# A change to a kernel

A Trainium2 kernel in raw Bass. Each change is traced through the code before it is run; then its result is given, and at the end why.

## The inputs

From the reference program:

~~~python
D_MODEL = 2048
BATCH = 1
SEQ = 256
DEPTH = 1
HEAD_DIM = 128
N_ATTN_HEADS = 8
ATTN_WIDTH = N_ATTN_HEADS * HEAD_DIM
CONV_CHANNELS = D_MODEL - ATTN_WIDTH
CONV_GROUPS = 8
MIX_WIDTH = ATTN_WIDTH + CONV_CHANNELS
IN_COLS = 3 * ATTN_WIDTH + 2 * CONV_CHANNELS
MOBA_BLOCK = 256
MOBA_TOPK = 3
Q_CHUNK = 64
CONV_WIDTH = 31
D_FF = 4 * D_MODEL
RMS_EPS = 1e-6
LN_EPS = 1e-5
DEPTH_2 = 2
GRID_W = 64
CTX_LEN = 256
HALF_DIM = HEAD_DIM // 2
AXIS_FREQS = HEAD_DIM // 4
ROPE_THETA = 10000.0
N_HEADS_A = 8
N_KV_A = 2
N_HEADS_B = 8
N_KV_B = 2
G_A = N_HEADS_A // N_KV_A
G_B = N_HEADS_B // N_KV_B
Q_BLOCK = 128
WINDOW = 128
BAND = Q_BLOCK + 2 * WINDOW
ATTN_SCALE = HEAD_DIM ** -0.5
NEG_INF = -1e30
Q_W = (N_HEADS_A + N_HEADS_B) * HEAD_DIM
KV_A_W = N_KV_A * HEAD_DIM
KV_B_W = N_KV_B * HEAD_DIM
KV_W = 2 * KV_A_W + 2 * KV_B_W
ATTN_WIDTH_2 = Q_W
EVEN_IN = Q_W + KV_W + ATTN_WIDTH_2
POOL_WIDTH = D_MODEL
POOL_SIZES = (2, 4, 8, 16)
N_POOL_GROUPS = len(POOL_SIZES)
EPS = 1e-6
def setup_inputs(seed=0):
    out = dict(first_inputs(seed))
    for name, value in second_inputs(seed + 1).items():
        if name != "x":
            out[name + "_2"] = value
    return out
def setup_inputs(seed=0):
    import zlib
    import numpy as np
    out = dict(_drawn_inputs(seed))
    spreads = {}
    factors = {'g_mix_pre': 2.945,
     'b_glu': 3.598,
     'ln_conv_g': 3.406,
     'ln_conv_b': 4.214,
     'g_mix_post': 3.649,
     'g_ffn_pre': 4.186,
     'g_ffn_post': 4.714,
     'ev_mod_b_2': 3.235,
     'ev_pre_g_2': 5.105,
     'ev_post_g_2': 22.478,
     'ev_q_norm_2': 8.0,
     'ev_k_norm_2': 8.0,
     'ev_sink_2': 8.0,
     'od_mod_b_2': 4.494,
     'od_pre_g_2': 4.745,
     'od_post_g_2': 23.053,
     'od_pool_scale_2': 3.255}
    for name, (base, spread) in spreads.items():
        noise = np.random.default_rng([zlib.crc32(name.encode()), seed]).standard_normal(out[name].shape)
        drawn = base * np.exp(spread * noise) if base else spread * noise
        out[name] = __import__('jax').numpy.asarray(drawn.astype(out[name].dtype))
    for name, factor in factors.items():
        out[name] = (out[name] * factor).astype(out[name].dtype)
    return out
~~~

## The kernel

This version passes the check below. Parts that the changes do not touch are left out, as marked.

~~~python
import math
from contextlib import ExitStack
import numpy as np
import concourse.bass as bass
import concourse.mybir as mybir
F32 = mybir.dt.float32
F32R = mybir.dt.float32r
ACT = mybir.ActivationFunctionType
ALU = mybir.AluOpType
AX = mybir.AxisListType
P = 128
T = 256
TT = T // P
D = 2048
KT = D // P
BW = 512
NBLK = D // BW
STEPS = 8
KPS = KT // STEPS
SLOTS = 4
FT = BW // P
# ... lines 22 to 26 left out
SCALE = HD ** -0.5
RMS_EPS = 1e-6
LN_EPS = 1e-5
POOL_PAD = 16
POOL_SIZES = (2, 4, 8, 16)
# ... lines 32 to 38 left out
BLOCK, ACC = {}, {}
_b = _a = 0
for _name, _nb, _na in PRODUCTS:
    BLOCK[_name], ACC[_name] = _b, _a
# ... lines 43 to 52 left out
MOD_VECTORS = dict(MOD_UNITS)
# ... lines 54 to 67 left out
_c = 0
for _name, _n in COLS:
# ... lines 70 to 76 stand in the diff
def build_program(nc, io, out):
    weights = {n: io[n].rearrange("(t p) n -> p t n", p=P)
               for n in ("w_in", "w_out", "w_ff1", "w_ff2", "ev_w_in", "ev_w_out", "od_w_in", "od_w_out", "od_pool_w")}
# ... lines 80 to 82 left out
    with ExitStack() as ctx:
        def sb(name, shape, dt=F32):
            return ctx.enter_context(nc.sbuf_tensor(name, shape, dt))
        def sem(name):
            return ctx.enter_context(nc.semaphore(name))
        raw = sb("raw", [P, 4, 4, BW])
# ... lines 89 to 93 left out
        a_hi, a_lo = a_pair[:, 0], a_pair[:, 1]
# ... lines 95 to 102 left out
        silu_c = sb("silu_c", [P, 2, KT])
        neg_sink = sb("neg_sink", [P, HEADS])
        mod_part = sb("mod_part", [P, 2, 2 * P // 4])
        quad = sb("quad", [P, P // 4])
        mod_cols = sb("mod_cols", [P, 8, KT])
        root_one = sb("root_one", [P, 1])
# ... lines 109 to 115 stand in the diff
        soft = sb("soft", [P, 2, 8])
        ln_rstd = sb("ln_rstd", [P, T])
        EV_GATE, EV_SHIFT, EV_SHIFT_C, EV_SCALE, EV_SCALE_C, OD_SHIFT, OD_SCALE, OD_GATE = range(8)
        banks = ctx.enter_context(nc.psum_tensor("banks", [P, 8, 512], F32))
        aux = banks[:, 4:8, :]
# ... lines 121 to 137 left out
        Y = view(R0, TT, D)
        X = view(R1, TT, D)
# ... lines 140 to 171 left out
        CTX_PAIRS = ((0, 1, 2, 3), (4, 5, 6, 7))
# ... lines 173 to 179 left out
        mod_tmp = view(R2 + 2048, 4, T)
# ... lines 181 to 186 left out
        def col(name, i, n=1):
            c = COL[name]
            return cols[:, bass.ds(c + i, n)] if not isinstance(i, int) else cols[:, c + i:c + i + n]
# ... lines 190 to 194 left out
        raw_in = [sem(f"raw_in{q}") for q in range(4)]
# ... lines 196 to 202 left out
        mod_summed = sem("mod_summed")
        mod_cols_ready = sem("mod_cols_ready")
# ... lines 205 to 210 stand in the diff
        grow_in = sem("grow_in")
        table_in = sem("table_in")
        h_out = sem("h_out")
        silu_ready = sem("silu_ready")
        dve_self = sem("dve_self")
        ssq_ready = sem("ssq_ready")
        var_ready = sem("var_ready")
        std_ready = sem("std_ready")
        h_ready = sem("h_ready")
        scale_ready = sem("scale_ready")
        tr_done = sem("tr_done")
        norm_hi = sem("norm_hi")
        norm_tmp = sem("norm_tmp")
        rstd_row = sem("rstd_row")
        rstd_ready = sem("rstd_ready")
        a_ready = sem("a_ready")
# ... lines 227 to 280 left out
        out_done = sem("out_done")
        def span(i, n):
# ... lines 283 to 289 stand in the diff
        def _(sp):
            def gate_to_dram(i, vector):
# ... lines 292 to 297 left out
            def load_block(b, w, row_tile, column, quarters=range(4)):
                for q in quarters:
                    sp.wait_ge(split_done, 8 * b + 2 * q + 2)
                    sp.dma_start(raw[:, q], w[:, row_tile(4 * q), column]).then_inc(raw_in[q], 16)
            def rows(first=0):
                return lambda k: slice(first + k, first + k + 4)
            sp.dma_start(X[:, 0, :], io["x"][0:P, :]).then_inc(x_first[0], 16)
            for n in range(2):
# ... lines 306 to 315 stand in the diff
                    sp.dma_start(qk_gain[:, 1, :], io["k_norm"].partition_broadcast(P)).then_inc(const_in, 16)
                    sp.dma_start(table[:, 0:512], io["dist_neg"]).then_inc(table_in, 16)
# ... lines 318 to 320 left out
            W = weights["w_out"]
            for u, (column, quarter) in enumerate(OUT_UNITS):
                sp.wait_ge(split_done, 8 * BLOCK["out"] + (2 * u + 2 if u < 4 else 8 + UNIT_ENDS[u - 4]))
                sp.dma_start(raw[:, u % 4], W[:, 4 * quarter:4 * quarter + 4, BW * column:BW * (column + 1)]
                             ).then_inc(raw_in[u % 4], 16)
# ... lines 326 to 443 left out
        @block.scalar
        def _(act):
# ... lines 446 to 452 stand in the diff
            def run_ahead(b):
                split_hi(b, range(4, 8))
                split_hi(b + 1, range(4))
# ... lines 456 to 460 left out
            def sums_of_squares(src, product, tiles=range(TT)):
                for tt in tiles:
                    nc.scalar.activation(product[:, tt, :], src[:, tt, :], ACT.Square, accum_out=norm_s[:, tt:tt + 1]).then_inc(ssq_ready, 1)
            def load_root():
                nc.scalar.activation(root_one[:], ones[:, 0:1], ACT.Sqrt)
            def root(n):
                act.wait_ge(var_ready, n + 1)
                nc.scalar.activation(norm_s[:, 4:6], norm_s[:, 2:4], ACT.Sqrt).then_inc(std_ready, 1)
            def norm_scaled(m, scale, hi, pairs):
                for j in pairs:
# ... lines 471 to 476 stand in the diff
                    for k in (2 * j, 2 * j + 1):
                        if j % 2:
# ... lines 479 to 490 stand in the diff
                act.wait_ge(a_ready, KT * 3 + (2 * j - 2 if j > 1 else 0))
                for k in (2 * j, 2 * j + 1):
                    nc.scalar.activation(mod_tmp[:, k % 4, :], norm_bank(3, k), ACT.Identity, bias=mod_cols[:, EV_SHIFT_C, k:k + 1],
                                         scale=mod_cols[:, EV_SCALE_C, k:k + 1]).then_inc(norm_tmp, 1)
                act.wait_ge(norm_tmp, NORM_TMP0[3] + 2 * j + 2)
                nc.scalar.activation(b_hi[:, 2 * j:2 * j + 2, :], mod_tmp[:, 2 * j % 4:2 * j % 4 + 2, :], ACT.Copy).then_inc(norm_hi, 2)
# ... lines 497 to 505 left out
            def residual_squares(columns):
                for c in columns:
                    for tt in range(TT):
                        act.wait_ge(h_ready, TT * c + tt + 1)
# ... lines 510 to 513 left out
            for n in range(2 * TT):
                tt, part = n // 2, slice(D // 2, D // 2 + BW) if n % 2 else slice(0, D // 2)
                act.wait_ge(x_first[max(n - 1, 0)], 16)
# ... lines 517 to 530 stand in the diff
                    split_hi(b, range(4, 8))
# ... lines 532 to 534 left out
                for f in range(FT):
                    e = nc.scalar.activation(sig[:, f, :], acc[0][:, T * f:T * (f + 1)], ACT.Sigmoid,
                                             bias=col("b_glu", 8 + 4 * i + f))
# ... lines 538 to 540 left out
            def qkv_read(n):
                half, part = n // 3, n % 3
                block_done(QKV + n)
                a2 = acc[n % 2][:, :]
                if part < 2:
                    e = nc.scalar.activation(qk_T[:, HEADS * part + FT * half:HEADS * part + FT * (half + 1), :],
                                             a2.rearrange("p (f t) -> p f t", f=FT), ACT.Copy)
                else:
                    e = nc.scalar.activation(v_tok1[:, :, BW * half:BW * (half + 1)], a2.rearrange("p (t n) -> p t n", t=TT), ACT.Copy)
                e.then_inc(acc_free, 1)
# ... lines 551 to 553 left out
            def ahead1(steps):
                for f in steps:
                    if not 24 <= f < 56:
                        split_hi(QKV + 3 + f // STEPS, [f % STEPS])
                        continue
                    unit, half = OUT_STEPS[f - 24]
                    act.wait_ge(step_done, 8 * BLOCK["out"] + f - 24 + 1)
                    act.wait_ge(raw_in[unit % 4], 16 * (BLOCK["out"] + unit // 4 + 1))
                    nc.scalar.activation(w_hi[:, f % SLOTS], raw[:, unit % 4, KPS * half:KPS * half + KPS, :],
                                         ACT.Copy).then_inc(hi_ready, 1)
# ... lines 564 to 570 left out
            def head_slot1(m):
# ... lines 572 to 575 left out
                if m < HEADS:
                    act.wait_ge(neg_max, m + 1)
                    for tt in range(TT):
                        e = nc.scalar.activation(prob1[:, p, tt, :], score1[p][:, T * tt:T * (tt + 1)], ACT.Exp,
                                                 bias=soft[:, p, 2 + tt:3 + tt], scale=SCALE, accum_out=soft[:, p, 4 + tt:5 + tt])
                    e.then_inc(exp_done, 1)
                    act.wait_ge(inv_ready, m + 1)
                    for tt in range(TT):
                        nc.scalar.activation(prob1[:, p, tt, :], prob1[:, p, tt, :], ACT.Copy,
                                             scale=soft[:, p, tt:tt + 1]).then_inc(prob_ready, 1)
# ... lines 586 to 594 stand in the diff
                head_slot1(m)
            ahead1([32])
# ... lines 597 to 606 left out
            for k in range(CONV_TILES + 1):
                if k < CONV_TILES:
                    nc.scalar.activation(conv_sq[:, k, :], conv_y[:, k, :], ACT.Silu, bias=col("ln_b", k),
                                         scale=col("ln_g", k)).then_inc(conv_sq_ready, 1)
# ... lines 611 to 676 left out
            for n in range(NBLK):
# ... lines 678 to 683 left out
                for tt in range(TT):
# ... lines 685 to 689 left out
                    if n == NBLK - 1:
                        act.wait_ge(ff_squared, TT * n + tt + 1)
# ... lines 692 to 701 stand in the diff
                pair_modulated(m, scale, shift, a_hi, [5, 6])
                split_hi(block, [6])
                pair_modulated(m, scale, shift, a_hi, [7])
                split_hi(block, [7])
            first_pairs(2, b + 1, mod_cols[:, EV_SCALE, :], mod_cols[:, EV_SHIFT, :])
            def q_block(b, par, n):
                block_done(b)
                nc.scalar.activation(q_sb[n % 2], acc[par][:, :], ACT.Copy).then_inc(acc_free, 1)
# ... lines 710 to 730 left out
            for n in range(3):
                b = BLOCK["evq"] + n
                pairs = CTX_PAIRS[n] if n < 2 else ()
# ... lines 734 to 828 left out
            for n in range(4):
# ... lines 830 to 847 left out
                row_block("evo", n, (n + 1) % 2)
# ... lines 849 to 856 stand in the diff
                nc.scalar.activation(b_hi[:, FT * g:FT * (g + 1), :], pooled, ACT.Copy).then_inc(u_hi, 1)
# ... lines 858 to 907 left out
        def _(dve):
            chain = [0]
            def link(ins):
                chain[0] += 1
                ins.then_inc(dve_self, 1)
                dve.wait_ge(dve_self, chain[0])
            def split_lo(b, steps):
                for s in steps:
                    dve.wait_ge(hi_ready, 8 * b + s + 1)
                    nc.vector.tensor_tensor(w_lo[:, s % SLOTS], raw[:, s // 2, KPS * (s % 2):KPS * (s % 2) + KPS, :],
                                            w_hi[:, s % SLOTS].bitcast(F32), ALU.subtract).then_inc(split_done, 1)
            def run_ahead(b, between=None):
                for m in range(4):
                    split_lo(b + (m >= 2), (4, 5) if m == 0 else (6, 7) if m == 1 else (0, 1) if m == 2 else (2, 3))
                    if between:
                        between(m)
# ... lines 924 to 947 left out
            def halves(unit, h0, n):
                for h in range(h0, h0 + n):
                    mod_step(unit, h // 2, h % 2)
            def three(unit, kt0):
                return lambda m: halves(unit, 2 * kt0 + (0, 2, 3, 5)[m], (2, 1, 2, 1)[m])
            def each(unit, h0, counts):
                return lambda m: halves(unit, h0 + sum(counts[:m]), counts[m])
# ... lines 955 to 972 left out
            ff_temp = [table[:], table[:]]
# ... lines 974 to 979 left out
            def mean_eps(n, total, result, meanwhile=None):
                nc.vector.tensor_scalar(norm_s[:, 2:4], total, 1.0 / D, RMS_EPS, ALU.mult, ALU.add).then_inc(var_ready, 1)
                if meanwhile:
                    meanwhile()
                dve.wait_ge(std_ready, n + 1)
                link(nc.vector.reciprocal(result, norm_s[:, 4:6]))
            def token_diagonals():
                for tt in range(TT):
                    nc.vector.tensor_scalar(token_diag[:, tt, :], ident[:], norm_s[:, 6 + tt:7 + tt], None,
# ... lines 989 to 996 stand in the diff
                for j in pairs:
                    tmp = mod_tmp[:, 2 * j % 4:2 * j % 4 + 2, :]
                    dve.wait_ge(norm_hi, KT * m + 2 * j + 2)
                    if j % 2:
                        if j > 1:
                            dve.wait_ge(a_ready, KT * m + 2 * j - 2)
                        for k in range(2):
                            n = 2 * j + k
                            e = nc.vector.tensor_scalar(tmp[:, k, :], norm_bank(m, n), scale[:, n:n + 1], shift[:, n:n + 1],
                                                        ALU.mult, ALU.add)
# ... lines 1007 to 1017 stand in the diff
                add_to_residual([3])
                pairs(2)
# ... lines 1020 to 1034 left out
            dve.sem_inc(head_out, 2)
            for tt in range(TT):
                part = slice(D // 2 + BW, D)
# ... lines 1038 to 1041 left out
            dve.wait_ge(ssq_ready, 2 * TT)
            link(nc.vector.tensor_reduce(norm_s[:, 0:2], ssq_part[:, :, 0:3], AX.X, ALU.add))
# ... lines 1044 to 1060 stand in the diff
                    pair, t, c = o // (2 * TAPS), o % (2 * TAPS) // 2, o % 2
                    ct = 2 * pair + c
                    src, y, w = conv_in[:, ct, t:t + T], conv_y[:, ct, :], col("w_dw", TAPS * ct + t)
                    if t == 0:
                        e = nc.vector.tensor_scalar(y, src, w, col("b_dw", ct), ALU.mult, ALU.add)
                    else:
                        dve.wait_ge(conv_tap, o - 1)
                        e = nc.vector.scalar_tensor_tensor(y, src, w, y, ALU.mult, ALU.add)
                    e.then_inc(conv_tap, 1)
                tap_now[0] += n
            for i in range(2):
# ... lines 1072 to 1083 stand in the diff
                    e = nc.vector.scalar_tensor_tensor(conv_in[:, FT * i + f, PAD:HPAD], acc[1][:, T * f:T * (f + 1)],
                                                       col("b_glu", FT * i + f), sig[:, f, :], ALU.add, ALU.mult)
# ... lines 1086 to 1091 left out
            def ahead1(f):
                if not 24 <= f < 56:
                    split_lo(QKV + 3 + f // STEPS, [f % STEPS])
                    return
                unit, half = OUT_STEPS[f - 24]
                dve.wait_ge(hi_ready, 8 * BLOCK["out"] + f - 24 + 1)
                nc.vector.tensor_tensor(w_lo[:, f % SLOTS], raw[:, unit % 4, KPS * half:KPS * half + KPS, :],
                                        w_hi[:, f % SLOTS].bitcast(F32), ALU.subtract).then_inc(split_done, 1)
# ... lines 1100 to 1112 left out
            def head_slot1(m):
# ... lines 1114 to 1116 left out
                if m < HEADS:
                    dve.wait_ge(exp_done, m + 1)
                    nc.vector.reciprocal(soft[:, p, 0:2], soft[:, p, 4:6]).then_inc(inv_ready, 1)
                if m < HEADS - 1:
                    softmax1(m + 1)
# ... lines 1122 to 1128 stand in the diff
                    if m < 7:
                        conv_taps((CONV_TILES * TAPS - tap_now[0]) // (7 - m))
# ... lines 1131 to 1136 left out
            nc.vector.tensor_scalar(ln_rstd[:], ln_mean, 1.0 / 1024, None, ALU.mult).then_inc(ln_centre, 1)
            dve.wait_ge(ln_centre, 1)
            nc.vector.tensor_tensor(conv_y, conv_y, ln_rstd[:].unsqueeze(1).to_broadcast([P, CONV_TILES, T]),
                                    ALU.subtract).then_inc(ln_centre, 1)
# ... lines 1141 to 1151 stand in the diff
            dve.wait_ge(conv_sq_ready, 2)
            link(nc.vector.reciprocal(ln_rstd[:], ln_rstd[:]))
            nc.vector.tensor_tensor(conv_y, conv_y, ln_rstd[:].unsqueeze(1).to_broadcast([P, CONV_TILES, T]),
                                    ALU.mult).then_inc(ln_act, 1)
            ahead1(36)
            for k in range(CONV_TILES):
                dve.wait_ge(conv_hi, k + 1)
                nc.vector.tensor_tensor(b_lo[:, HEADS + k, :], conv_sq[:, k, :], b_hi[:, HEADS + k, :].bitcast(F32),
                                        ALU.subtract).then_inc(conv_ready, 1)
                if k in (0, 2, 5):
                    ahead1({0: 37, 2: 38, 5: 39}[k])
            def gained(squares, i, source, each_tile=None, tiles=range(TT)):
                for tt in tiles:
                    dve.wait_ge(y_squared, squares + tt + 1)
# ... lines 1166 to 1171 left out
            dve.wait_ge(grow_in, 16)
            for i in range(3):
# ... lines 1174 to 1185 stand in the diff
                for c in columns:
                    for tt in range(TT):
# ... lines 1188 to 1193 stand in the diff
            xy_count = [0]
            def gained_products(i, tiles=range(TT)):
                for tt in tiles:
                    part = slice(BW * i, BW * (i + 1))
                    xy_count[0] += 1
                    if xy_count[0] > TT:
# ... lines 1200 to 1217 stand in the diff
            gain = col("g_ffn_pre", 0, KT)
            add_to_residual(range(2))
# ... lines 1220 to 1223 left out
            split_lo(BLOCK["ff"], [3])
            add_to_residual([3])
# ... lines 1226 to 1232 stand in the diff
            split_lo(BLOCK["ff"], [5])
            norm_scaled(1, gain, a_hi, a_lo, range(6, 8))
            split_lo(BLOCK["ff"], (6, 7))
            def spread(p, start, end, total, hidden=1, outer=1):
                weight = lambda places: sum(hidden if q // 8 % 8 < 4 else outer for q in places)
                done = lambda q: total * weight(range(start, q)) // weight(range(start, end))
                return done(p), done(p + 1) - done(p)
            def ff_mods(n):
                def turn(unit, part, sums_before, temp, p, start):
                    first, count = spread(p, start, start + 5 * MOD_VECTORS[unit], 4 * MOD_VECTORS[unit])
                    if count:
# ... lines 1244 to 1264 stand in the diff
                                                col("ev_post_g", 0, KT), ALU.mult).then_inc(gate_cols, 1)
                    if p == 132:
# ... lines 1267 to 1314 left out
            def last_add(n, tiles=range(TT)):
                for tt in tiles:
# ... lines 1317 to 1320 left out
                    part = ff_sum[:, tt, BW * n:BW * (n + 1)]
                    nc.vector.tensor_tensor(part, part, outer_acc(FF_GROUPS - 1, n)[:, BW * tt:BW * (tt + 1)],
                                            ALU.add).then_inc(ff_tile, 1)
            def ff_gained(n, tiles=range(TT)):
                for tt in tiles:
                    dve.wait_ge(ff_squared, TT * n + tt + 1)
                    part = ff_sum[:, tt, BW * n:BW * (n + 1)]
# ... lines 1328 to 1332 left out
            for n in range(NBLK):
                each_ahead(BLOCK["ff"] + 28 + n, ff_beside(FF_GROUPS - 1, 4 + n), 8 if n < NBLK - 1 else 6)
                if n < NBLK - 1:
                    last_add(n)
                    dve.wait_ge(ff_tile, TT * (n + 1))
                    dve.sem_inc(acc_free, 1)
# ... lines 1339 to 1344 left out
            last_add(NBLK - 1, [1])
            dve.wait_ge(ff_tile, TT * NBLK)
# ... lines 1347 to 1353 stand in the diff
                dve.wait_ge(q_sq, m + 1)
                link(nc.vector.tensor_reduce(head_s[:, 0:8], rope_t[0].rearrange("p (h d) -> p h d", h=8), AX.X, ALU.add))
                nc.vector.tensor_scalar(head_s[:, 0:8], head_s[:, 0:8], 1.0 / HD, RMS_EPS, ALU.mult, ALU.add).then_inc(head_var, 1)
# ... lines 1357 to 1377 left out
            for n in range(3):
                b = BLOCK["evq"] + n
                pairs = CTX_PAIRS[n] if n < 2 else ()
# ... lines 1381 to 1477 left out
            for n in range(4):
# ... lines 1479 to 1481 left out
                if n < NBLK - 1:
                    gained(2 * (NBLK + n), n, acc[(n + 1) % 2], gained_tile)
                    dve.wait_ge(gained_tile, TT * (NBLK + n + 1))
                    dve.sem_inc(acc_free, 1)
# ... lines 1486 to 1488 left out
                gained_products(NBLK - 1, [tt])
            last_tile(0)
# ... lines 1491 to 1497 stand in the diff
            nc.vector.memset(u_pad, 0.0).then_inc(u_zero, 1)
            def pool_windows(g):
                size = POOL_SIZES[g]
                bufs = (win_a, win_b)
                def add(level):
                    w, out_of = 2 ** (level + 1), 8 - 2 ** level
                    lo, hi = POOL_PAD - out_of, POOL_PAD + T + out_of
# ... lines 1505 to 1511 left out
                def part(m):
# ... lines 1513 to 1521 left out
                    if m == 2:
                        mean = bufs[(levels - 1) % 2][:, :, POOL_PAD:POOL_PAD + T]
                        link(nc.vector.tensor_tensor(mean, mean, inv_cnt[:, g, :].unsqueeze(1).to_broadcast([P, FT, T]), ALU.mult))
                        nc.vector.tensor_tensor(pooled, mean, u_pad[:, :, POOL_PAD:POOL_PAD + T], ALU.subtract).then_inc(u_pooled, 1)
                    if m == 3:
                        dve.wait_ge(u_hi, g + 1)
                        nc.vector.tensor_tensor(b_lo[:, FT * g:FT * (g + 1), :], pooled, b_hi[:, FT * g:FT * (g + 1), :].bitcast(F32),
                                                ALU.subtract).then_inc(u_ready, 1)
                return part
            def gate_sum(n):
# ... lines 1532 to 1538 stand in the diff
                    if windows:
                        windows(m)
                    if n > 4 and m == 0:
                        gate_sum(n - 5)
                    each("od_gate", 10 + sum(sum(c) for c in gate_steps[:n]), gate_steps[n])(m)
# ... lines 1544 to 1551 stand in the diff
            b = BLOCK["pool"]
            for g in range(4):
                if g == 0:
                    gate_sum(3)
                if g == 3:
                    mod_out(4, [(OD_GATE, col("od_mod_b", 2 * KT, KT))])
                    nc.vector.tensor_tensor(mod_cols[:, OD_GATE, :], mod_cols[:, OD_GATE, :], col("od_post_g", 0, KT),
                                            ALU.mult).then_inc(gate_cols, 1)
# ... lines 1560 to 1584 left out
        def _(pe):
# ... lines 1586 to 1642 left out
            def product(b, a, out, form, hi, lo, ready=None, per=1, base=0, beside=None, by_tile=False):
                pe.wait_ge(acc_free, a + 1)
                for s in range(STEPS):
# ... lines 1646 to 1651 left out
                    if ready is not None:
                        pe.wait_ge(ready, base + (KPS * s + KPS - 1) // per + 1)
                    pe.wait_ge(split_done, 8 * b + s + 9)
                    form(b, s, out, hi, lo).then_inc(step_done, 1)
                    if beside:
                        beside(s)
            def transposes(m, src, groups=range(KT // 2)):
# ... lines 1659 to 1673 stand in the diff
                            tile = src[:, tt, P * (2 * j + k):P * (2 * j + k + 1)]
# ... lines 1675 to 1678 left out
                    e.then_inc(tr_done, 1)
# ... lines 1680 to 1682 left out
            def norm_product(m, b, a, form, lead):
                keep_warm(WARM[m])
                transposes(m, X, range(lead))
                pe.wait_ge(acc_free, a + 1)
                for s in range(STEPS):
                    pe.wait_ge(a_ready, KT * m + KPS * s + KPS)
                    pe.wait_ge(split_done, 8 * b + s + 9)
                    (wide_step(b, s, a_pair, wide_acc[0]) if form is wide_step
# ... lines 1691 to 1696 stand in the diff
                            e = nc.tensor.matmul(aux[:, 0, P * tt:P * (tt + 1)], ones[:], token_diag[:, tt, :], start=True, stop=True)
                        e.then_inc(rstd_row, 1)
            def sum_mod(unit, vectors, u):
# ... lines 1700 to 1703 left out
                for v in range(vectors):
                    parts = mod_part[:, v, :].rearrange("p (k c) -> p c k", c=4)
                    for c in range(4):
                        e = nc.tensor.matmul(aux[32 * c:32 * (c + 1), 3, KT * v:KT * (v + 1)], quad[:], parts[:, c, :],
                                             start=True, stop=True)
# ... lines 1709 to 1715 stand in the diff
            for n in range(1, 4):
                product(BLOCK["u"] + n, ACC["u"] + n, acc[n % 2], step_feature, a_hi, a_lo)
            def qkv_step(n, s):
# ... lines 1719 to 1723 left out
                form(b, s, acc[n % 2][:, :], a_hi, a_lo).then_inc(step_done, 1)
# ... lines 1725 to 1844 left out
            for n in range(4):
                def ctx_beside(s):
                    if n < 3 and s in (1, 3, 5, 6):
                        transposes(3, Y, [CTX_PAIRS[n - 1][(s + 1) // 2 - 1 if s < 6 else 3]])
                if n:
# ... lines 1850 to 1856 stand in the diff
                x_acc, ctx_acc = kv_acc[m]
                pe.wait_ge(acc_free, ACC["evkv"] + 1 + m)
                for s in range(STEPS):
# ... lines 1860 to 1863 left out
                    step_tokens(b, s, ctx_acc, b_hi, b_lo).then_inc(step_done, 1)
# ... lines 1865 to 1919 left out
            for n in range(4):
                product(BLOCK["evo"] + n, ACC["evo"] + n, acc[(n + 1) % 2], step_tokens, b_hi, b_lo, z_ready, FT, 0,
                        by_tile=n == 3)
# ... lines 1923 to 1929 stand in the diff
                for par in range(2):
# ... lines 1931 to 1944 left out
def shape_constants():
# ... lines 1946 to 1956 left out
    count = [np.clip(pos + w // 2, 0, T) - np.clip(pos - w // 2, 0, T) for w in POOL_SIZES]
# ... lines 1958 to 1967 left out
def kernel(**inputs):
# ... lines 1969 to 1996 left out
    io = {n[3:]: nc.dram_tensor(n, v.shape, mybir.dt.from_np(v.dtype), kind="ExternalInput").ap() for n, v in arrays.items()}
# ... lines 1998 to 2001 left out
~~~

## The check

Each version is built for the chip and then run in the instruction-level simulator with its race detector on. The run must end, and the outputs must be finite and agree with the reference within bounds. A version can fail by a data race, a semaphore race, a deadlock, NaN or inf, wrong values, a read of memory that it has not written, or a refusal by the build. The simulator fills memory that was never written with NaN and refuses most reads of bytes that still belong to an earlier tile. The race detector takes semaphore waits and drains, with what follows from them, as order. Queue order serves between TensorE's matmuls and transposes, except in the row-tile case below; on another engine it does not order a compute instruction's write after an earlier compute instruction's read, whatever the distance. It also counts as data races, when nothing orders them, two engines on one PSUM bank and 32-partition quadrant, reads included; two matmuls from different row tiles of one tiling mode into one bank and quadrant; and two Pool instructions in which different Q7 cores both read or both write the same 16 partitions, the cores being counted from each operand's start partition. A wait on an engine's compute instruction covers its earlier compute instructions. Most reads of SBUF or PSUM bytes last written under another tensor's name are refused, padding included.

## Change 1, to the kernel above

~~~diff
--- before.py
+++ after.py
@@ -70,7 +70,7 @@
     COL[_name] = _c
     _c += _n
 NCOLS = _c
-NORM_TMP0 = {2: 0, 3: KT // 2, 4: KT // 2 + KT}
+NORM_TMP0 = {2: 0, 3: KT // 2 - 2, 4: KT // 2 - 2 + KT}
 R0, R1, R2, R3, SCRATCH = 0, 4096, 8192, 10240, 11264
 HPAD = T + PAD
 UPAD = T + 2 * POOL_PAD
@@ -109,7 +109,7 @@
         ssq_part = sb("ssq_part", [P, TT, NBLK])
         yy_part = sb("yy_part", [P, TT, NBLK])
         xy_part = sb("xy_part", [P, TT, NBLK])
-        sums = sb("sums", [P, 4, TT])
+        sums = sb("sums", [P, 5, TT])
         resid_s = sb("resid_s", [P, TT])
         norm_s = sb("norm_s", [P, 8])
         head_s = sb("head_s", [P, 16])
@@ -205,6 +205,9 @@
         const_in = sem("const_in")
         ident_in = sem("ident_in")
         cols_in = sem("cols_in")
+        raw_first = sem("raw_first")
+        head_cols = sem("head_cols")
+        pair_tmp = sem("pair_tmp")
         x_first = [sem(f"x_first{i}") for i in range(3)]
         tile_done = sem("tile_done")
         x_in = sem("x_in")
@@ -283,7 +286,7 @@
             return slice(i, i + n) if isinstance(i, int) else bass.ds(i, n)
         def norm_bank(m, k):
             j = k // 2
-            return aux[:, 2 + j % 2 if m == 3 else j % 4, T * (k % 2):T * (k % 2) + T]
+            return aux[:, 2 + j % 2 if m == 3 else 3 if k == 1 else j % 4, T * (k % 2):T * (k % 2) + T]
         block = ctx.enter_context(nc.Block())
         HEAD1, HEAD2 = 0, HEADS
         @block.sync
@@ -306,10 +309,12 @@
                 half = slice(D // 2 * n, D // 2 * (n + 1))
                 sp.dma_start(X[:, 1, half], io["x"][P:2 * P, half]).then_inc(x_first[1 + n], 16)
             sp.dma_start(ident[:], io["ident"]).then_inc(ident_in, 16)
+            W = weights["w_in"]
+            sp.dma_start(raw[:, 0, 0:KPS], W[:, 0:KPS, 4096:4096 + BW]).then_inc(raw_first, 16)
             sp.dma_start(cols[:], io["cols"]).then_inc(cols_in, 16)
-            W = weights["w_in"]
+            sp.dma_start(raw[:, 0, KPS:2 * KPS], W[:, KPS:2 * KPS, 4096:4096 + BW]).then_inc(raw_in[0], 16)
             for n, c0 in enumerate((4096, 3072, 4096 + BW, 3072 + BW)):
-                load_block(BLOCK["u"] + n, W, rows(), slice(c0, c0 + BW))
+                load_block(BLOCK["u"] + n, W, rows(), slice(c0, c0 + BW), range(0 if n else 1, 4))
                 if n == 0:
                     sp.dma_start(quad[:], io["quad"]).then_inc(const_in, 16)
                     sp.dma_start(qk_gain[:, 0, :], io["q_norm"].partition_broadcast(P)).then_inc(const_in, 16)
@@ -446,7 +451,7 @@
             def split_hi(b, steps):
                 for s in steps:
                     act.wait_ge(step_done, 8 * b + s + 1)
-                    if s % 2 == 0:
+                    if s % 2 == 0 and (s or not isinstance(b, int) or b):
                         act.wait_ge(raw_in[s // 2], 16 * (b + 1))
                     nc.scalar.activation(w_hi[:, s % SLOTS], raw[:, s // 2, KPS * (s % 2):KPS * (s % 2) + KPS, :],
                                          ACT.Copy).then_inc(hi_ready, 1)
@@ -471,6 +476,14 @@
                     act.wait_ge(tr_done, KT // 2 * m + j + 1)
                     for k in (2 * j, 2 * j + 1):
                         nc.scalar.activation(hi[:, k, :], norm_bank(m, k), ACT.Copy, scale=scale[:, k:k + 1]).then_inc(norm_hi, 1)
+            def first_column(m, scale, shift, hi):
+                act.wait_ge(tr_done, KT // 2 * m + 1)
+                if m > 2:
+                    act.wait_ge(a_ready, KT * m)
+                nc.scalar.activation(mod_tmp[:, 0, :], norm_bank(m, 0), ACT.Identity, bias=shift[:, 0:1],
+                                     scale=scale[:, 0:1]).then_inc(pair_tmp, 1)
+                act.wait_ge(pair_tmp, m - 1)
+                nc.scalar.activation(hi[:, 0, :], mod_tmp[:, 0, :], ACT.Copy).then_inc(pair_tmp, 1)
             def pair_modulated(m, scale, shift, hi, pairs):
                 for j in pairs:
                     act.wait_ge(tr_done, KT // 2 * m + j + 1)
@@ -479,12 +492,11 @@
                             nc.scalar.activation(hi[:, k, :], norm_bank(m, k), ACT.Identity, bias=shift[:, k:k + 1],
                                                  scale=scale[:, k:k + 1]).then_inc(norm_hi, 1)
                         else:
-                            if m > 2 or k > 3:
-                                act.wait_ge(a_ready, KT * m + 2 * j - 2)
+                            act.wait_ge(a_ready, KT * m + 2 * j - 2)
                             nc.scalar.activation(mod_tmp[:, k % 4, :], norm_bank(m, k), ACT.Identity, bias=shift[:, k:k + 1],
                                                  scale=scale[:, k:k + 1]).then_inc(norm_tmp, 1)
                     if j % 2 == 0:
-                        act.wait_ge(norm_tmp, NORM_TMP0[m] + j + 2)
+                        act.wait_ge(norm_tmp, NORM_TMP0[m] + j)
                         nc.scalar.activation(hi[:, 2 * j:2 * j + 2, :], mod_tmp[:, 2 * j % 4:2 * j % 4 + 2, :], ACT.Copy).then_inc(norm_hi, 2)
             def ctx_pair(j):
                 act.wait_ge(tr_done, KT // 2 * 3 + j + 1)
@@ -517,14 +529,18 @@
                 nc.scalar.activation(Y[:, tt, part], X[:, tt, part], ACT.Square,
                                      accum_out=ssq_part[:, tt, n % 2:n % 2 + 1]).then_inc(ssq_ready, 1)
             root(0)
+            act.wait_ge(raw_first, 16)
+            split_hi(0, [0])
             act.wait_ge(cols_in, 16)
             gain = col("g_mix_pre", 0, KT)
-            split_hi(0, [0])
             for j in range(KT // 2):
                 norm_scaled(0, gain, a_hi, [j])
                 if j:
+                    if j == 1:
+                        act.wait_ge(raw_in[0], 16)
                     split_hi(0, [j])
-            nc.scalar.activation(silu_c[:].rearrange("p a k -> p (a k)"), col("c", 0, 2 * KT), ACT.Silu).then_inc(silu_ready, 1)
+                if j == 4:
+                    nc.scalar.activation(silu_c[:].rearrange("p a k -> p (a k)"), col("c", 0, 2 * KT), ACT.Silu).then_inc(silu_ready, 1)
             for i in range(2):
                 b = BLOCK["u"] + 2 * i
                 if i:
@@ -586,9 +602,10 @@
                 if m >= 2:
                     head_read1(m - 2)
                 if m < 4:
-                    ahead1(range(6 * m + 4, 6 * m + 10))
-                    if m:
-                        qkv_read(2 + m)
+                    for k in range(6):
+                        ahead1([6 * m + 4 + k])
+                        if m and k == 2 * m - 1:
+                            qkv_read(2 + m)
                 elif m < HEADS:
                     ahead1([24 + m])
             for m in range(HEADS):
@@ -692,10 +709,12 @@
                         if tt == TT - 1:
                             root(3)
                         gained_squares(0, n, [tt])
-            split_hi(b + 1, (2, 3))
+            split_hi(b + 1, [2])
             root(4)
+            split_hi(b + 1, [3])
             def first_pairs(m, block, scale, shift):
-                pair_modulated(m, scale, shift, a_hi, range(4))
+                first_column(m, scale, shift, a_hi)
+                pair_modulated(m, scale, shift, a_hi, range(1, 4))
                 split_hi(block, [4])
                 pair_modulated(m, scale, shift, a_hi, [4])
                 split_hi(block, [5])
@@ -849,8 +868,9 @@
                 if n:
                     act.wait_ge(y_squared, TT * (NBLK + n + 1))
                     gained_squares(1, n - 1)
-            split_hi(b + 1, (2, 3))
+            split_hi(b + 1, [2])
             root(7)
+            split_hi(b + 1, [3])
             first_pairs(4, b + 1, mod_cols[:, OD_SCALE, :], mod_cols[:, OD_SHIFT, :])
             def u_round(g):
                 act.wait_ge(u_pooled, g + 1)
@@ -989,8 +1009,8 @@
                                             ALU.mult).then_inc(scale_ready, 1)
             def norm_scaled(m, scale, hi, lo, pairs):
                 for j in pairs:
-                    dve.wait_ge(norm_hi, KT * m + 2 * j + 2)
                     for k in (2 * j, 2 * j + 1):
+                        dve.wait_ge(norm_hi, KT * m + (k + 1 if j == 0 else 2 * j + 2))
                         nc.vector.scalar_tensor_tensor(lo[:, k, :], norm_bank(m, k), scale[:, k:k + 1],
                                                        hi[:, k, :].bitcast(F32), ALU.mult, ALU.subtract).then_inc(a_ready, 1)
             def pair_modulated(m, scale, shift, hi, lo, pairs):
@@ -1007,11 +1027,19 @@
                         link(e)
                     nc.vector.tensor_tensor(lo[:, 2 * j:2 * j + 2, :], tmp, hi[:, 2 * j:2 * j + 2, :].bitcast(F32),
                                             ALU.subtract).then_inc(a_ready, 2)
+            def first_pair(m, scale, shift, hi, lo):
+                dve.wait_ge(tr_done, KT // 2 * m + 1)
+                link(nc.vector.tensor_scalar(mod_tmp[:, 1, :], norm_bank(m, 1), scale[:, 1:2], shift[:, 1:2], ALU.mult, ALU.add))
+                link(nc.vector.tensor_copy(hi[:, 1, :], mod_tmp[:, 1, :]))
+                dve.sem_inc(norm_hi, 2)
+                dve.wait_ge(pair_tmp, m)
+                nc.vector.tensor_tensor(lo[:, 0:2, :], mod_tmp[:, 0:2, :], hi[:, 0:2, :].bitcast(F32), ALU.subtract).then_inc(a_ready, 2)
             def first_pairs(m, block, scale, shift):
                 def pairs(*js):
                     pair_modulated(m, scale, shift, a_hi, a_lo, js)
+                head_residual(1)
+                first_pair(m, scale, shift, a_hi, a_lo)
                 add_to_residual([1])
-                pairs(0)
                 add_to_residual([2])
                 pairs(1)
                 split_lo(block, [2])
@@ -1044,17 +1072,20 @@
             dve.wait_ge(ident_in, 16)
             mean_eps(0, norm_s[:, 0:2], norm_s[:, 6:8])
             token_diagonals()
+            split_lo(0, [0])
             dve.wait_ge(cols_in, 16)
             gain = col("g_mix_pre", 0, KT)
-            split_lo(0, [0])
             for j in range(KT // 2):
                 norm_scaled(0, gain, a_hi, a_lo, [j])
                 if j:
                     split_lo(0, [j])
+                if j in (5, 7):
+                    if j == 5:
+                        dve.wait_ge(silu_ready, 1)
+                    halves("ev_gate", (j - 5) // 2, 1)
             dve.wait_ge(const_in, 48)
             nc.vector.tensor_scalar(neg_sink[:], col("sink", 0, HEADS), -1.0, None, ALU.mult)
             link(nc.vector.memset(conv_in[:, :, 0:PAD], 0.0))
-            dve.wait_ge(silu_ready, 1)
             tap_now = [0]
             def conv_taps(n):
                 for o in range(tap_now[0], min(tap_now[0] + n, CONV_TILES * TAPS)):
@@ -1072,12 +1103,12 @@
                 b = BLOCK["u"] + 2 * i
                 if i == 0:
                     split_lo(b + 1, (0, 1))
-                    halves("ev_gate", 0, 2)
+                    halves("ev_gate", 2, 1)
                     split_lo(b + 1, (2, 3))
-                    halves("ev_gate", 2, 2)
+                    halves("ev_gate", 3, 1)
                 else:
                     run_ahead(b, lambda m: conv_taps(7 + m % 2))
-                run_ahead(b + 1, each("ev_gate", 4, (2, 2, 2, 2)) if i == 0 else lambda m: conv_taps(7 + m % 2))
+                run_ahead(b + 1, each("ev_gate", 4, (1, 1, 1, 1)) if i == 0 else lambda m: conv_taps(7 + m % 2))
                 block_done(b + 1)
                 dve.wait_ge(acc_free, 2 + ACC["u"] + 2 * i + 1)
                 for f in range(FT):
@@ -1122,7 +1153,7 @@
                 if m < 4:
                     for k in range(6):
                         ahead1(6 * m + k + 4)
-                        conv_taps(4 if k else 3)
+                        conv_taps(3 if k == 0 or m == 3 else 4)
                         if k == 2 and m >= 2:
                             head_low1(m - 2)
                 else:
@@ -1141,11 +1172,11 @@
             ahead1(31)
             ahead1(32)
             head_low1(HEADS - 2)
-            halves("ev_gate", 12, 1)
+            halves("ev_gate", 8, 1)
             ahead1(33)
             head_low1(HEADS - 1)
             ahead1(34)
-            halves("ev_gate", 13, 2)
+            halves("ev_gate", 9, 2)
             ahead1(35)
             dve.wait_ge(ln_sum, 2)
             nc.vector.tensor_scalar(ln_rstd[:], ln_var, 1.0 / 1024, LN_EPS, ALU.mult, ALU.add).then_inc(ln_act, 1)
@@ -1174,12 +1205,12 @@
                 for f in range(40 + 4 * i, 44 + 4 * i):
                     ahead1(f)
                     if f % 2:
-                        halves("ev_gate", 15 + 2 * i + f % 4 // 2, 1)
+                        halves("ev_gate", 11 + 2 * i + f % 4 // 2, 1)
                 gained(2 * i, i, out_acc[i])
             for f in range(52, 58):
                 ahead1(f)
                 if f < 56:
-                    halves("ev_gate", 21 + f - 52, 1)
+                    halves("ev_gate", 17 + f - 52, 1)
             gained(6, 3, out_acc[3], None, [0])
             dve.wait_ge(y_squared, TT * NBLK)
             def add_to_residual(columns=range(NBLK)):
@@ -1188,6 +1219,12 @@
                         part = slice(BW * c, BW * (c + 1))
                         nc.vector.scalar_tensor_tensor(X[:, tt, part], Y[:, tt, part], resid_s[:, tt:tt + 1], X[:, tt, part],
                                                        ALU.mult, ALU.add).then_inc(h_ready, 1)
+            def head_residual(second):
+                for tt in range(TT):
+                    part = slice(T * second, T * (second + 1))
+                    e = nc.vector.scalar_tensor_tensor(X[:, tt, part], Y[:, tt, part], resid_s[:, tt:tt + 1], X[:, tt, part],
+                                                       ALU.mult, ALU.add)
+                    e.then_inc(h_ready if second else head_cols, 1)
             def post_scale(n, meanwhile=None):
                 link(nc.vector.tensor_reduce(norm_s[:, 0:2], ssq_part[:], AX.X, ALU.add))
                 mean_eps(n, norm_s[:, 0:2], resid_s[:], meanwhile)
@@ -1200,18 +1237,24 @@
                         dve.wait_ge(xy_done, xy_count[0] - TT)
                     nc.vector.scalar_tensor_tensor(xy_junk[:, tt, :], Y[:, tt, part], 1.0, X[:, tt, part], ALU.mult, ALU.mult,
                                                    accum_out=xy_part[:, tt, i:i + 1]).then_inc(xy_done, 1)
-            def residual_sums(n, squares, meanwhile):
+            def residual_sums(n, squares):
                 dve.wait_ge(yy_done, squares)
                 dve.wait_ge(xy_done, squares)
-                xx, yy, xy, t = (sums[:, i, :] for i in range(4))
+                xx, yy, xy, t, base = (sums[:, i, :] for i in range(5))
                 nc.vector.tensor_reduce(yy, yy_part[:], AX.X, ALU.add)
                 link(nc.vector.tensor_reduce(xy, xy_part[:], AX.X, ALU.add))
                 link(nc.vector.tensor_tensor(t, yy, resid_s[:], ALU.mult))
                 link(nc.vector.scalar_tensor_tensor(t, xy, 2.0, t, ALU.mult, ALU.add))
                 link(nc.vector.tensor_tensor(t, t, resid_s[:], ALU.mult))
+                nc.vector.scalar_tensor_tensor(norm_s[:, 2:4], t, 1.0 / D, base, ALU.mult, ALU.add).then_inc(var_ready, 1)
+                head_residual(0)
+                dve.wait_ge(std_ready, n + 1)
+                link(nc.vector.reciprocal(norm_s[:, 6:8], norm_s[:, 4:6]))
+                token_diagonals()
                 link(nc.vector.tensor_tensor(xx, xx, t, ALU.add))
-                mean_eps(n, xx, norm_s[:, 6:8], meanwhile)
-                token_diagonals()
+                residual_base()
+            def residual_base():
+                link(nc.vector.tensor_scalar(sums[:, 4, :], sums[:, 0, :], 1.0 / D, RMS_EPS, ALU.mult, ALU.add))
             post_scale(1, lambda: gained(6, 3, out_acc[3], None, [1]))
             dve.wait_ge(x_in, 16)
             dve.wait_ge(acc_free, 2 + ACC["ff"])
@@ -1226,7 +1269,7 @@
             norm_scaled(1, gain, a_hi, a_lo, [2, 3])
             dve.wait_ge(ssq_ready, 2 * TT + 8)
             link(nc.vector.tensor_reduce(sums[:, 0, :], ssq_part[:], AX.X, ALU.add))
-            mean_eps(2, sums[:, 0, :], norm_s[:, 6:8])
+            mean_eps(2, sums[:, 0, :], norm_s[:, 6:8], residual_base)
             token_diagonals()
             split_lo(BLOCK["ff"], [4])
             norm_scaled(1, gain, a_hi, a_lo, range(4, 6))
@@ -1244,21 +1287,21 @@
                         turn_parts(unit, first // 4, part + first // 4, sums_before, temp, first % 4, count)
                 def go(i):
                     p = 8 * n + i
-                    if 6 <= p < 17:
-                        first, count = spread(p, 6, 17, 7)
-                        halves("ev_gate", 25 + first, count)
-                    elif 17 <= p < 22:
-                        turn("ev_gate", 0, 0, ff_temp, p, 17)
-                    elif 22 <= p < 102:
-                        halves("ev_shift", *spread(p, 22, 102, 32, 3, 4))
-                    elif 102 <= p < 112:
-                        turn("ev_shift", 0, 1, ff_temp, p, 102)
-                    elif 112 <= p < 192:
-                        halves("ev_scale", *spread(p, 112, 192, 32, 3, 4))
-                    elif 192 <= p < 202:
-                        turn("ev_scale", 0, 2, ff_temp, p, 192)
-                    elif 204 <= p < 244:
-                        halves("od_shift", *spread(p, 204, 244, 16))
+                    if 6 <= p < 28:
+                        first, count = spread(p, 6, 28, 11)
+                        halves("ev_gate", 21 + first, count)
+                    elif 28 <= p < 33:
+                        turn("ev_gate", 0, 0, ff_temp, p, 28)
+                    elif 33 <= p < 111:
+                        halves("ev_shift", *spread(p, 33, 111, 32, 3, 4))
+                    elif 111 <= p < 121:
+                        turn("ev_shift", 0, 1, ff_temp, p, 111)
+                    elif 121 <= p < 199:
+                        halves("ev_scale", *spread(p, 121, 199, 32, 3, 4))
+                    elif 199 <= p < 209:
+                        turn("ev_scale", 0, 2, ff_temp, p, 199)
+                    elif 209 <= p < 246:
+                        halves("od_shift", *spread(p, 209, 246, 16))
                     if p == 68:
                         mod_out(0, [(EV_GATE, col("ev_mod_b", 32, KT))])
                         nc.vector.tensor_tensor(mod_cols[:, EV_GATE, :], mod_cols[:, EV_GATE, :],
@@ -1347,7 +1390,7 @@
             dve.sem_inc(acc_free, 1)
             dve.wait_ge(ff_squared, TT * NBLK)
             post_scale(3, lambda: last_tile(1))
-            residual_sums(4, TT * NBLK, lambda: add_to_residual([0]))
+            residual_sums(4, TT * NBLK)
             first_pairs(2, BLOCK["evq"], mod_cols[:, EV_SCALE, :], mod_cols[:, EV_SHIFT, :])
             dve.wait_ge(table_in, 32)
             def head_norm(m, src, gain):
@@ -1491,7 +1534,7 @@
             dve.wait_ge(y_squared, 2 * TT * NBLK)
             post_scale(6, lambda: last_tile(1))
             dve.sem_inc(acc_free, 1)
-            residual_sums(7, 2 * TT * NBLK, lambda: add_to_residual([0]))
+            residual_sums(7, 2 * TT * NBLK)
             first_pairs(4, BLOCK["odu"], mod_cols[:, OD_SCALE, :], mod_cols[:, OD_SHIFT, :])
             dve.wait_ge(table_in, 48)
             dve.wait_ge(a_ready, 5 * KT)
@@ -1532,7 +1575,7 @@
                 dve.wait_ge(low_out, 4 * FF_GROUPS + 4 + n + 1)
                 g4 = silu_g[:, FT * n:FT * (n + 1), :]
                 nc.vector.tensor_tensor(g4, wide_high[n % 2], g4, ALU.add).then_inc(acc_free, 1)
-            gate_steps = [(1, 1, 1, 0)] * 2 + [(1, 0, 1, 0)] * 2 + [(0, 0, 0, 0)] + [(1, 1, 1, 1)] * 2 + [(2, 2, 0, 0)]
+            gate_steps = [(1, 0, 1, 0), (1, 1, 1, 0), (1, 0, 1, 0), (1, 0, 1, 0), (0, 0, 0, 1), (1, 1, 1, 1), (1, 1, 1, 1), (2, 2, 0, 0)]
             for n in range(8):
                 windows = pool_windows(n - 1) if 1 <= n <= 4 else None
                 def beside(m):
@@ -1544,8 +1587,8 @@
                     if n == 7 and m == 2:
                         mod_turn("od_gate", 0, 0, 4, raw_temp)
                 if n == 0:
-                    split_lo(BLOCK["odu"] + 1, range(4))
                     for m in range(4):
+                        split_lo(BLOCK["odu"] + 1, [m])
                         beside(m)
                 else:
                     run_ahead(BLOCK["odu"] + n, beside)
@@ -1659,15 +1702,17 @@
                 if m != 1:
                     pe.wait_ge(scale_ready, TT * (m + 1))
                 for j in groups:
-                    if m in (1, 2, 4):
+                    if m in (2, 4) and j == 0:
+                        pe.wait_ge(head_cols, TT * m // 2)
+                    elif m in (1, 2, 4):
                         pe.wait_ge(h_ready, TT * NBLK * {1: 0, 2: 1, 4: 2}[m] + TT * (j // 2 + 1))
                     if m == 3:
                         if j > 1:
                             pe.wait_ge(norm_tmp, NORM_TMP0[3] + 2 * j - 2)
                         else:
                             pe.wait_ge(a_ready, 3 * KT)
-                    elif j > 3:
-                        pe.wait_ge(a_ready, KT * m + 2 * j - 6)
+                    elif j > 2:
+                        pe.wait_ge(a_ready, KT * m + max(2 * j - 6, 2))
                     for k in range(2):
                         for tt in range(TT):
                             o = norm_bank(m, 2 * j + k)[:, P * tt:P * (tt + 1)]
@@ -1691,6 +1736,8 @@
                      else form(b, s, acc[0][:, :], a_hi, a_lo)).then_inc(step_done, 1)
                     if s + lead < KT // 2:
                         transposes(m, X, [s + lead])
+                    if m == 0 and s == STEPS - 1:
+                        pe.wait_ge(ident_in, 16)
                     if m == 1 and s == 5:
                         pe.wait_ge(scale_ready, 2 * TT)
                         for tt in range(TT):
@@ -1709,7 +1756,6 @@
                 e.then_inc(mod_summed, 1)
             pe.sem_inc(step_done, SLOTS)
             pe.sem_inc(pv_done, 2)
-            pe.wait_ge(ident_in, 16)
             pe.wait_ge(ones_ready, 1)
             pe.wait_ge(x_first[0], 16)
             norm_product(0, BLOCK["u"], ACC["u"], step_feature, 3)
@@ -1850,7 +1896,7 @@
                     product(BLOCK["evq"] + n, ACC["evq"] + n, acc[n % 2], step_tokens, a_hi, a_lo, beside=ctx_beside)
                     q_transposes(n - 1, q_tiles)
                 else:
-                    norm_product(2, BLOCK["evq"], ACC["evq"], step_tokens, 4)
+                    norm_product(2, BLOCK["evq"], ACC["evq"], step_tokens, 3)
             pe.wait_ge(a_ready, 4 * KT)
             for m in range(2):
                 b = BLOCK["evkv"] + m
@@ -1923,7 +1969,7 @@
                 if n == 1:
                     sum_mod("od_scale", 2, 3)
             pe.wait_ge(mod_cols_ready, 4)
-            norm_product(4, BLOCK["odu"], ACC["odu"], wide_step, 4)
+            norm_product(4, BLOCK["odu"], ACC["odu"], wide_step, 3)
             for g in range(1, 4):
                 wide_product(BLOCK["odu"] + g, ACC["odu"] + g, g % 2)
             with pe.Fori(0, 2) as i:
~~~

### Trace

1. Hunks in order.
 - `NORM_TMP0` lowered by 2; `sums` gains row 4; new semaphores `raw_first`, `head_cols`, `pair_tmp`.
 - `norm_bank`: k=1 moves to aux bank 3, except for m=3.
 - SP: block 0's quarter 0 is split into two DMAs (`raw_first`, `raw_in[0]`). `split_hi` skips its wait for b=0, s=0.
 - ACT: `first_column` added, `pair_modulated` waits changed, Silu moved to j=4, `qkv_read` interleaved, splits 2 and 3 placed around the roots.
 - DVE: per-k waits, `first_pair`, `head_residual`, `residual_base`, mod halves rescheduled, tap counts, `gate_steps`.
 - PE: `head_cols` wait, wait for j>2, lead 3, `ident_in` wait moved.

2. Raw loads. ACT waits `raw_first` 16 before step 0 and `raw_in[0]` 16 before step 1. `raw_in[0]` still rises 16 per block, so block 1 expects 32. Block 1's q=0 load waits `split_done` 10, meaning both first splits on top of the initial 8. DVE's early `split_lo(0,[0])` reads raw behind `hi_ready` 1, which carries ACT's wait. Nothing reads a half too early.

3. Is ident missing for PE? The m=0 transposes wait `scale_ready`. DVE's `token_diagonals` is behind `dve.wait_ge(ident_in, 16)` and writes `token_diag`. PE's own wait returns at s=7, before any later product. `keep_warm`'s body is left out; `ones_ready` still precedes it.

4. Bank 3 for k=1. Pair 0 now uses bank 0 cols 0:256 and bank 3 cols 256:512. Pair 3 rewrites all of bank 3. For j=3 PE waits `a_ready` KT*m + max(0,2) = +2; j=4 gives +2, j=5 +4, j=7 +8 (bank 3 again, pair 3 consumed). The +2 comes after both DVE reads, and DVE's own waits cover ACT's. With lead 3, s=0..4 issue j=3..7, all eight pairs in total.
 While ACT reads bank 0 in `first_column`, DVE reads bank 3, so no two engines meet. In m=0 and m=1, DVE reads k=0 in bank 0 while ACT reads k=1 in bank 3, also separate.

5. Earlier users of bank 3. For m=1, if `out_acc[3]` lies there, its DVE reads precede the `h_ready` increments PE waits on, and DVE has waited `y_squared` TT*NBLK, which covers ACT's squares. For m=2 and m=4, mod sums use aux bank 3; `mod_out` is on DVE ahead of `head_cols` and `scale_ready`, and PE also waits `mod_cols_ready` 4 before m=4.

6. `head_cols`. Each `residual_sums` adds 2. PE wants TT*m//2: 2 at m=2, 4 at m=4. Pair 0 reads X cols 0:256, exactly `head_residual(0)`. Pair 1 reads 256:512 and waits `h_ready` base+2, given by `head_residual(1)`. Total `h_ready` per pass remains 8. X is overwritten after `xy_done`, so the product reads are finished. `resid_s` is linked in `mean_eps`.

7. Arithmetic of the sums. `residual_base` gives xx/D + eps after `mean_eps(2)`'s sum. At n=4, variance is t/D + base = (xx+t)/D + eps. Then xx += t under a link and base is remade for n=7. Every producer of t and base is linked. Row 4 exists in the [P,5,TT] buffer, is written before its first read, and no stale value is used.

8. `pair_tmp`. m=2: ACT raises it to 1, waits m-1=1, copy makes 2; DVE waits 2. m=4: 3, waits 3, copy makes 4; DVE waits 4. ACT at m=4 waits `a_ready` 64 before reusing slot 0, and four passes of 16 make 64. The subtract in `first_pair` thus sees both columns of `hi` and `mod_tmp`.

9. Does a mixed `norm_hi` admit a semaphore race? DVE issues `sem_inc(norm_hi, 2)` before its own wait of KT*m+4. ACT's earlier increments were all waited for in the preceding pass. At the wait the 2 from DVE are always in, so only ACT's pair 1 can supply the other 2. No other printed waiter exists. DVE's writes of `mod_tmp[:,1]` and `hi[:,1]` are linked and come after `tr_done` 17 or 33, which is behind PE's old reads of `a_hi`. `tensor_copy` SBUF to SBUF is legal on VectorE.

10. `norm_tmp`. m=2 now adds 2 for each of pairs 2, 4, 6 = 6, matching `NORM_TMP0[3]` = 6; m=3 adds 16, giving 22 = `NORM_TMP0[4]`. The ACT waits become base+2, +4, +6 for j=2, 4, 6. Slot k%4 for k=4 waits `a_ready` +2, so pair 0's low half was taken.

11. Cycle at m=2? DVE's `var_ready` 5 feeds `root(4)`, ACT's `split_hi(b+1,[2])` before it needs the previous block's step and its own load on `raw_in[1]`. DVE gets `std_ready`, makes diagonals; PE transposes pair 0; ACT and DVE produce pair 0; PE does step 0 and then j=3. ACT's pair 3 waits for that, while DVE goes on to pairs 1 and 2, which ACT has already issued. No cycle. m=4 has the same shape.

12. Silu. ACT runs it after `split_hi(0,[4])`; DVE waits after `split_lo(0,[5])`, which already needs a later ACT instruction. No cycle there.

13. Mod halves of ev_gate: 0,1; 2,3; 4..7; 8; 9,10; 11..16; 17..20; 21..31, making 32 with no repeat. The turns occupy 28..32, 111..120, 199..208; od_shift still gets 16. `gate_steps` sums 2+3+2+2+1+4+4+4 = 22, as before. The loads behind `mod_step` and the places of PE's `sum_mod` in the feed-forward part are left out, so whether the halves at j=5 and 7, or the later turns, meet a queue blocked behind them cannot be read. The printed consumers at p=68 and p=132 still come after 32 and, if the second is ev_shift's, after 120.

14. Taps. 60, then 90 beside the first three `qkv` blocks, then 23*3+18 = 87, leaving 11, shared 3+4+4 over m=4..6: all 248. `qkv_read(3)` follows f=11, whose split already needed step 7; read 4 follows f=19, read 5 follows f=27. Each wait is already met, and acc is freed earlier.

15. Forecast. All counts close. The riskiest new access is DVE's read of `norm_bank(m, 1)` in bank 3 against PE's pair 3, closed by `pe.wait_ge(a_ready, KT * m + max(2 * j - 6, 2))`. The remaining doubt is a deadlock from the unseen mod loads and sums. A pass is expected.

Verdict before the run: it passes the check (chance of passing: 81 in 100).

### Result

The version passed the check. It also gave the right result on a Trainium2 chip.

## Why change 1 passed

A near version failed with a semaphore race:

~~~text
SemaphoreRace: Activation (I-2499) increments semaphore 136:norm_hi from 34 to 35 and is not ordered after DVE (I-5803)'s wait for it >= 34, which can be met by DVE (I-5802) (incremented it to 33) and also by this update: on hardware the wait may pass after either.
~~~

From that version to this one:

~~~diff
--- before.py
+++ after.py
@@ -483,6 +483,6 @@
                 nc.scalar.activation(mod_tmp[:, 0, :], norm_bank(m, 0), ACT.Identity, bias=shift[:, 0:1],
                                      scale=scale[:, 0:1]).then_inc(pair_tmp, 1)
-                act.wait_ge(pair_tmp, m // 2)
-                nc.scalar.activation(hi[:, 0, :], mod_tmp[:, 0, :], ACT.Copy).then_inc(norm_hi, 1)
+                act.wait_ge(pair_tmp, m - 1)
+                nc.scalar.activation(hi[:, 0, :], mod_tmp[:, 0, :], ACT.Copy).then_inc(pair_tmp, 1)
             def pair_modulated(m, scale, shift, hi, pairs):
                 for j in pairs:
@@ -1031,6 +1031,7 @@
                 dve.wait_ge(tr_done, KT // 2 * m + 1)
                 link(nc.vector.tensor_scalar(mod_tmp[:, 1, :], norm_bank(m, 1), scale[:, 1:2], shift[:, 1:2], ALU.mult, ALU.add))
-                nc.vector.tensor_copy(hi[:, 1, :], mod_tmp[:, 1, :]).then_inc(norm_hi, 1)
-                dve.wait_ge(norm_hi, KT * m + 2)
+                link(nc.vector.tensor_copy(hi[:, 1, :], mod_tmp[:, 1, :]))
+                dve.sem_inc(norm_hi, 2)
+                dve.wait_ge(pair_tmp, m)
                 nc.vector.tensor_tensor(lo[:, 0:2, :], mod_tmp[:, 0:2, :], hi[:, 0:2, :].bitcast(F32), ALU.subtract).then_inc(a_ready, 2)
             def first_pairs(m, block, scale, shift):
~~~

The fragile place is `first_pair`. Two engines build `hi` for pair 0, while ACT then runs straight on to pair 1 and increments `norm_hi` again without waiting for DVE.

In the near version ACT's column 0 and DVE's `tensor_copy` each added 1 to `norm_hi`, and DVE waited for `KT * m + 2`, which is 34 at m=2. ACT's column 0 plus its first increment from pair 1 also make 34 without DVE's copy. The message shows this ambiguity: DVE goes to 33, the wait is for 34, and an Activation update from 34 to 35 is not ordered after that wait.

Here ACT's column 0 counts on `pair_tmp`, which only ACT increments, so `dve.wait_ge(pair_tmp, m)` means exactly that ACT's copy is done (2, then 4). DVE's copy is closed by `link(...)` on `dve_self`. Only then does `dve.sem_inc(norm_hi, 2)` restore the count. The next DVE wait on `norm_hi`, 36 at m=2, needs those 2 and both columns of ACT's pair 1, which precede ACT's later increments.

The rule, that an increment which could meet a wait in place of one that it counts must be ordered after the wait or after the increments that the wait counted, fits the message. The Trainium skill's PSUM page warns that a sequencer-only increment does not signal completion. The preceding `link` supplies the completion.

The trace in hindsight. The forecast was right. Steps 8 and 9 decided it: `pair_tmp` runs 1, 2, then 3, 4 against DVE waits of 2 and 4, and DVE's 2 on `norm_hi` precede its own wait for `KT * m + 4`.

Step 9 is false in "No other printed waiter exists": DVE's `norm_scaled` and the later pairs of its `pair_modulated` also wait on `norm_hi`. The conclusion for pair 1 stands.

Step 15 ranked bank 3 as the riskiest access; the near version broke at the semaphore of step 9. Steps 3, 5 and 13 leaned partly on left-out lines (`keep_warm`, the place of `out_acc[3]`, the mod loads and sums). The pass settles the deadlock doubt of steps 13 and 15.

To carry over. When a pair once produced by one engine is split between two, check whether the faster engine's next increments can satisfy the join's wait; count each engine's part on a semaphore that it alone increments, and complete the work before a bare `sem_inc` stands for it.
